# A change to a kernel

A Trainium2 kernel in Tile. Each change is traced through the code before it is run; then its result is given, and at the end why.

## The inputs

From the reference program:

~~~python
D_MODEL = 2048
BATCH = 1
SEQ = 512
DEPTH = 2
N_MIXERS = 2
GRID_W = 64
N_META = 16
NORM_EPS = 1e-6
ATTN_HEADS = 16
ATTN_KV_HEADS = 8
ATTN_GROUP = ATTN_HEADS // ATTN_KV_HEADS
ATTN_HEAD_DIM = 128
ATTN_WIDTH = ATTN_HEADS * ATTN_HEAD_DIM
ATTN_KV_WIDTH = ATTN_KV_HEADS * ATTN_HEAD_DIM
ATTN_IN = 2 * ATTN_WIDTH + 2 * ATTN_KV_WIDTH
Q_BLOCK = 128
ROPE_THETA = 10000.0
ROPE_AXIS_DIM = ATTN_HEAD_DIM // 2
GLA_HEADS = 4
GLA_KEY_DIM = D_MODEL // 2
GLA_VALUE_DIM = D_MODEL
GLA_HEAD_K = GLA_KEY_DIM // GLA_HEADS
GLA_HEAD_V = GLA_VALUE_DIM // GLA_HEADS
GLA_GATE_RANK = 16
GLA_GATE_NORMALIZER = 16.0
GLA_CHUNK = 64
GLA_IN = 2 * GLA_KEY_DIM + 2 * GLA_VALUE_DIM + 2 * GLA_GATE_RANK
N_ATTN_LAYERS = (DEPTH + 1) // 2
N_GLA_LAYERS = DEPTH // 2
kernel_name = "hybrid_attn_gla_interleaved_encoder"
_drawn_inputs = setup_inputs
def setup_inputs(seed: int = 0) -> dict:
    key = jax.random.key(seed)
    ks = jax.random.split(key, 13)
    f32 = jnp.float32
    nrm = lambda k, shape, scale: jax.random.normal(k, shape, f32) * scale
    return {
        "x": nrm(ks[0], (BATCH, SEQ, D_MODEL), 1.0),
        "meta_tokens": nrm(ks[1], (N_META, D_MODEL), 1.0),
        "pre_norm": 1.0 + nrm(ks[2], (DEPTH, D_MODEL), 0.02),
        "post_norm": 1.0 + nrm(ks[3], (DEPTH, D_MODEL), 0.02),
        "attn_w_in": nrm(ks[4], (N_ATTN_LAYERS, D_MODEL, ATTN_IN), D_MODEL ** -0.5),
        "attn_q_norm": 1.0 + nrm(ks[5], (N_ATTN_LAYERS, ATTN_HEAD_DIM), 0.02),
        "attn_k_norm": 1.0 + nrm(ks[6], (N_ATTN_LAYERS, ATTN_HEAD_DIM), 0.02),
        "attn_w_out": nrm(ks[7], (N_ATTN_LAYERS, ATTN_WIDTH, D_MODEL), ATTN_WIDTH ** -0.5),
        "gla_w_in": nrm(ks[8], (N_GLA_LAYERS, D_MODEL, GLA_IN), D_MODEL ** -0.5),
        "gla_gk_up": nrm(ks[9], (N_GLA_LAYERS, 2, GLA_GATE_RANK, GLA_KEY_DIM), GLA_GATE_RANK ** -0.5),
        "gla_gk_bias": nrm(ks[10], (N_GLA_LAYERS, 2, GLA_KEY_DIM), 0.1),
        "gla_o_norm": 1.0 + nrm(ks[11], (N_GLA_LAYERS, GLA_HEAD_V), 0.02),
        "gla_w_out": nrm(ks[12], (N_GLA_LAYERS, GLA_VALUE_DIM, D_MODEL), GLA_VALUE_DIM ** -0.5),
    }
def setup_inputs(seed=0):
    import zlib
    import numpy as np
    out = dict(_drawn_inputs(seed))
    spreads = {}
    factors = {'attn_k_norm': 2.782, 'gla_o_norm': 4.811}
    for name, (base, spread) in spreads.items():
        noise = np.random.default_rng([zlib.crc32(name.encode()), seed]).standard_normal(out[name].shape)
        drawn = base * np.exp(spread * noise) if base else spread * noise
        out[name] = __import__('jax').numpy.asarray(drawn.astype(out[name].dtype))
    for name, factor in factors.items():
        out[name] = (out[name] * factor).astype(out[name].dtype)
    return out
~~~

## The kernel

This version passes the check below. Parts that the changes do not touch are left out, as marked.

~~~python
import heapq
from itertools import chain
from contextlib import ExitStack
import concourse.bass as bass
import concourse.tile as tile
from concourse import bass_utils, mybir
from concourse.masks import make_identity
from concourse._compat import with_exitstack
F32 = mybir.dt.float32
F32R = mybir.dt.float32r
I32 = mybir.dt.int32
AF = mybir.ActivationFunctionType
ALU = mybir.AluOpType
AX = mybir.AxisListType
PSUM = bass.MemoryType.PSUM
DRAM = bass.MemoryType.DRAM
P = 128
D = 2048
KT = D // P
SEQ = 512
META = 16
T = SEQ + META
HALF = T // 2
EPS = 1e-6
HALVES = ((0, HALF), (HALF, T))
REAL = ((0, SEQ),)
HEADS = 16
KV = 8
# ... lines 29 to 35 stand in the diff
    def after(self, dt, fn):
        self.n += 1
        heapq.heappush(self.heap, (self.t + dt, self.n, fn))
    def pop(self):
        t, _, fn = heapq.heappop(self.heap)
        self.t = max(self.t, t)
        fn()
    def step(self, cost):
        end = self.t + cost
        while self.heap and self.heap[0][0] <= end:
            self.pop()
        self.t = max(self.t, end)
    def drive(self, gen):
        h = {"done": False}
        def go():
            try:
                dt = next(gen)
            except StopIteration:
                h["done"] = True
                return
            self.after(dt, go)
        self.after(0.0, go)
        return h
    def finish(self, *hs):
        while not all(h["done"] for h in hs):
# ... lines 61 to 66 left out
    ctx: ExitStack,
    tc: tile.TileContext,
    x, meta_tokens, pre_norm, post_norm, attn_w_in, attn_q_norm, attn_k_norm, attn_w_out,
    gla_w_in, gla_gk_up, gla_gk_bias, gla_o_norm, gla_w_out, rope_cos, rope_sin, out,
):
    nc = tc.nc
    V, A, G, PE = nc.vector, nc.scalar, nc.gpsimd, nc.tensor
    clk = Clock()
    def pool(stack, name, bufs=1, **kw):
        return stack.enter_context(tc.tile_pool(name=name, bufs=bufs, reuse_waits="tile", **kw))
    const = pool(ctx, "const")
    scratch = pool(ctx, "scratch", space=DRAM)
    upool = pool(ctx, "upool")
    wpool = pool(ctx, "wpool", 3)
    ps_p = pool(ctx, "ps_p", 3, space=PSUM)
# ... lines 82 to 88 stand in the diff
    with tc.high_priority():
        A.preload_act_table_set("natural_log_exp_and_others")
    ident = const.tile([P, P], F32, name="ident")
    make_identity(nc, ident)
    ones = const.tile([P, P], F32, name="ones")
    V.memset(ones, 1.0)
    ones_r = const.tile([P, P], F32R, name="ones_r")
    V.tensor_copy(ones_r, ones)
    cols = const.tile([P, P], F32, name="cols")
    def col(i):
        return cols[:, i:i + 1]
    PRE, POST, BIAS, ONORM, QN, KN = 0, 32, 64, 80, 84, 85
    uh = upool.tile([P, KT, T], F32R, name="uh")
    ul = upool.tile([P, KT, T], F32R, name="ul")
    def split(hi, lo, src):
        A.copy(hi, src)
        V.tensor_tensor(lo, src, hi.bitcast(F32), op=ALU.subtract)
    def rsqrt_inplace(t):
        A.activation(t, t, AF.Ln)
        A.activation(t, t, AF.Exp, scale=-0.5)
    def sigmoid(o, g):
        A.activation(o, g, AF.Exp, scale=-1.0)
        A.activation(o, o, AF.Ln, bias=1.0)
        A.activation(o, o, AF.Exp, scale=-1.0)
    def weights(src, ahead=AHEAD, queue=nc.sync, own=None):
        n = src.shape[-1]
        with tc.high_priority(ahead):
            raw = wpool.tile([P, 1024], F32, tag="wraw", name="wraw", bufs=2)
# ... lines 117 to 121 left out
    def three(ps, wh, wl, k, a, b, first, last):
        PE.matmul(ps, wh, uh[:, k, a:b], start=first, stop=False)
        PE.matmul(ps, wh, ul[:, k, a:b], start=False, stop=False)
        PE.matmul(ps, wl, uh[:, k, a:b], start=False, stop=last)
    def project(src, c0, parts, evac, last_k=None, ws=None):
        ws = ws or [weights(src[:, k0:k0 + 8, c0:c0 + P]) for k0 in (0, 8)]
        for a, b in parts:
            ps = ps_p.tile([P, 512], F32, tag="pp", name="pp")[:, :b - a]
            for k in range(KT):
                wh, wl = ws[k // 8]
                three(ps, wh[:, k % 8], wl[:, k % 8], k, a, b, k == 0, k == KT - 1)
                clk.step(3 * (b - a + 7) / 2400)
                if last_k and (a, b) == parts[-1]:
                    last_k(k)
            evac(ps, a, b)
    def group(srcs, accs, extra, ahead=AHEAD, halves=0, units=None):
        units = units or {}
        order = [(k, p) for p in (0, 1) for k in range(halves)] + [(k, None) for k in range(halves, KT)]
        for k, part in order:
# ... lines 141 to 145 left out
            for ps, i, off, a, b in accs:
                if part is not None and (a, b) != HALVES[part]:
# ... lines 148 to 152 left out
    T1, T3, T4, T2 = range(0, 4 * HALF, HALF)
    KH = KT // 2
    def combine(th, tl, xs, raw=None, n_raw=0, pace=2.4):
# ... lines 156 to 161 left out
        for k in range(KH):
            x = xs[k % len(xs)]
            u = [t[:, k:k + KH + 1:KH].bitcast(F32) for t in (uh, ul)]
            if k >= n_raw:
                V.tensor_tensor(x.rearrange("p (j t) -> p j t", j=2), *u, op=ALU.add)
            q = x.rearrange("p (j t) -> p j t", j=4)
            V.tensor_tensor(q[:, 0:2], q[:, 1::2], q[:, 0:2], op=ALU.subtract)
            V.tensor_tensor(q[:, 3], q[:, 3], q[:, 0], op=ALU.subtract)
            V.tensor_tensor(q[:, 2], q[:, 2], q[:, 3], op=ALU.subtract)
            split(th[:, k], tl[:, k], x)
            load(k + len(xs))
            yield pace
    def seven(src, c, ys, th, tl, free, ps_x):
        def quarter(t, i, j):
            with tc.high_priority(AHEAD + 200):
                nc.sync.dma_start(out=t.rearrange("p (k n) -> p k n", n=P),
                                  in_=src[:, j * KH:(j + 1) * KH, c + i * P:c + (i + 1) * P])
            return t
        def parts(raw):
            with tc.high_priority(AHEAD):
                hi = wpool.tile([P, 1024], F32R, tag="whi", name="whi")
                lo = wpool.tile([P, 1024], F32R, tag="wlo", name="wlo")
# ... lines 184 to 190 stand in the diff
                ps = ps_x.tile([P, 512], F32, tag="x", name="px")[:, :HALF]
            bh, bl = b
            for k in range(KH):
                PE.matmul(ps, w[0][:, k], bh[:, k], start=k == 0 and not more, stop=False, skip_group_check=more)
                PE.matmul(ps, w[0][:, k], bl[:, k], start=False, stop=False, skip_group_check=more)
                PE.matmul(ps, w[1][:, k], bh[:, k], start=False, stop=k == KH - 1,
                          skip_group_check=more)
                clk.step(3 * (HALF + 7) / 2400)
            return ps
        def add(o, ps, y):
            with tc.high_priority(AHEAD + 100):
                V.tensor_tensor(o, ps, y, op=ALU.add)
        def of_u(j, n):
            a, b = HALVES[n]
            return [t[:, j * KH:(j + 1) * KH, a:b] for t in (uh, ul)]
        def of_t(o):
            return [t[:, :, o:o + HALF] for t in (th, tl)]
        a11, a21, a22, s, a12, spare = free
        for t, i, j in ((a11, 0, 0), (a12, 0, 1), (a21, 1, 0), (a22, 1, 1)):
            quarter(t, i, j)
        y1, y2 = ys
        l, r = slice(0, HALF), slice(HALF, T)
        w1 = parts(a11)
        w6 = parts(a12)
        sums(s, a21, a22, ALU.add)
        sums(a21, a11, a21)
        sums(a11, s, a11)
        w2 = parts(a11)
        p1 = ps_p.tile([P, 512], F32, tag="pp", name="pp")[:, :HALF]
        product(w1, of_u(0, 0), p1)
        A.copy(y1[:, l], p1)
        add(y1[:, l], product(w6, of_u(1, 0)), y1[:, l])
        product(w2, of_t(T2), p1, True)
        A.copy(y1[:, r], p1)
        p5 = product(parts(s), of_t(T1))
        A.copy(y2[:, r], p5)
        sums(a11, a12, a11)
        product(parts(a21), of_t(T3), p1, True)
        add(y2[:, r], p1, y2[:, r])
        product(parts(a11), of_u(1, 1), p5, True)
        add(y1[:, r], p5, y1[:, r])
        product(parts(a22), of_t(T4), p1, True)
        A.copy(y2[:, l], p1)
        return [spare, a21, a12, a11, s, a22]
    w_in0 = attn_w_in[0].rearrange("(k p) n -> p k n", p=P)
# ... lines 236 to 238 left out
    TOK = [(t, t * P, P if t < 4 else META) for t in range(5)]
# ... lines 240 to 243 left out
    erow = c0.tile([P, T], F32, name="erow")
    rcol = c0.tile([P, 5], F32, name="rcol")
    def take(wcol):
        qws.append(qws.pop(0))
# ... lines 248 to 253 left out
    def rotate(qw, qs):
# ... lines 255 to 257 left out
        G.tensor_tensor(qw, qw, cos, op=ALU.mult)
        G.tensor_tensor(qs, qs, sin, op=ALU.mult)
        G.tensor_tensor(qw, qw, qs, op=ALU.add)
    def rope(qw, sq, outs, steps):
        rotate(qw, wk.tile([P, T], F32, tag="qs", name="qs"))
        sh = wk.tile([P, T], F32R, tag="sh", name="sh", bufs=1)
        sl = wk.tile([P, T], F32R, tag="sl", name="sl", bufs=1)
        split(sh, sl, sq)
        f = sq
        def sums(a, b):
# ... lines 268 to 270 left out
            with tc.high_priority(AHEAD):
                V.scalar_tensor_tensor(f[:, a:b], ps, 1.0 / P, erow[:, a:b], op0=ALU.mult, op1=ALU.add)
        def late():
# ... lines 274 to 277 left out
        for step, part in zip(steps, HALVES):
            clk.after(step, lambda part=part: sums(*part))
        clk.after(steps[2], late)
    def qk_tiles(p, n):
        kh, kl = [p.tile([P, T], F32R, name=f"k{w}{n}") for w in "hl"]
        qh, ql = [p.tile([P, 2 * T], F32R, name=f"q{w}{n}") for w in "hl"]
        outs = ([(kh, kl, 0, T)], [(qh[:, :T], ql[:, :T], 0, T)],
                [(qh[:, Q1:], ql[:, Q1:], 0, SEQ), (qh[:, T:Q1], ql[:, T:Q1], SEQ, T)])
        return (qh, ql, kh, kl), outs
    Q1 = T + META
    qws = [c0.tile([P, T], F32, name=f"qw{i}") for i in range(3)]
    vt = c0.tile([P, T], F32, name="vt")
# ... lines 290 to 293 left out
    ps_t = pool(st, "ps_t", 2, space=PSUM)
    rows = sp.tile([P, P], F32, name="rows")
    rows0 = sp.tile([KT, P], F32, name="rows0")
    G.memset(rows, 0.0)
    nc.sync.dma_start(out=rows0, in_=pre_norm[0].rearrange("(r p) -> r p", p=P))
    xt = sp.tile([P, 4, D], F32, name="xt")
    xm = sp.tile([META, D], F32, name="xm")
# ... lines 301 to 304 left out
    raw0, raw1 = [wpool.tile([P, 1024], F32, tag="wraw", name="wraw", bufs=2) for _ in range(2)]
    unit0 = {(i, 0): [wpool.tile([P, 1024], F32R, tag=t, name=t) for t in ("whi", "wlo")] for i in range(2)}
    def load_w(i, k, m, queue=nc.sync):
        raw, c, n = ((raw0, 2048, P), (raw1, 0, 256))[i]
        queue.dma_start(out=raw[:, k * n:(k + m) * n].rearrange("p (k n) -> p k n", n=n),
                        in_=w_in0[:, k:k + m, c:c + n])
    def split_w(i, k, m):
# ... lines 312 to 314 left out
        if i and k == 0:
            G.tensor_copy(hi, raw[:, c])
            G.tensor_tensor(lo, raw[:, c], hi.bitcast(F32), op=ALU.subtract)
# ... lines 318 to 329 left out
    warm = ps_t.tile([P, 512], F32, tag="t", name="warm")
    for _ in range(13):
        PE.matmul(warm[:, :P], ones_r, ones_r, start=True, stop=True)
    accs, banks = [], []
    for i, (si, off) in enumerate(((0, 0), (1, 0), (1, P))):
        for j, (a, b) in enumerate(HALVES):
# ... lines 336 to 341 left out
            accs.append((ps, si, off, a, b))
            banks.append((i, ps, a, b))
    with tc.high_priority():
        ct = accs[-1][0]
        PE.transpose(ct[:, :KT], rows0, ident[:KT, :KT])
        pre0 = sp.tile([P, KT], F32, name="pre0")
        A.copy(pre0, ct[:, :KT])
# ... lines 349 to 354 left out
    def meta():
        mt = ps_t.tile([P, 512], F32, tag="t", name="mt")[:, :KT * META].rearrange("p (k m) -> p k m", m=META)
        for k in range(KT):
            PE.transpose(mt[:, k], xm[:, k * P:(k + 1) * P], ident[:META, :META])
        h0m = sp.tile([P, KT, META], F32, name="h0m")
        V.tensor_copy(h0m, mt)
        nc.gpsimd.dma_start(out=h0_d[:, :, SEQ:].rearrange("k p m -> p k m"), in_=h0m)
        um = sp.tile([P, KT, META], F32, name="um")
        V.tensor_tensor(um, h0m, pre0.unsqueeze(2).broadcast_to([P, KT, META]), op=ALU.mult)
# ... lines 364 to 367 left out
    def start_k(k):
        pt = ps_t.tile([P, 512], F32, tag="t", name="pt")
        for t in range(4):
            PE.transpose(pt[:, t * P:(t + 1) * P], xs[t][:, k * P:(k + 1) * P], ident)
# ... lines 372 to 374 left out
        h0 = s2.tile([P, SEQ], F32, tag="h0", name="h0", bufs=6)
        A.copy(h0, pt)
        nc.gpsimd.dma_start(out=h0_d[k][:, :SEQ], in_=h0)
        if k >= 4 and todo:
            square(*todo.pop(0), pt)
        if k >= 8 and todo:
            square(*todo.pop(0), None)
    todo = [(q, t) for q in range(4) for t in range(5)]
    def square(q, t, pt):
        n, c = TOK[t][2], q * 512
        xq, total = xs[t][:, c:c + 512], ssq[:n, t, q:q + 1]
        if pt is not None:
            A.activation(pt[:n], xq, AF.Square, accum_out=total)
        else:
            junk = s2.tile([P, 512], F32, tag="junk", name="junk", bufs=1)[:n]
# ... lines 390 to 409 left out
    group([(w_in0, 2048, P), (w_in0, 0, 256)], accs, start, 0, halves=3,
          units={(i, 0): [t.rearrange("p (k n) -> p k n", n=n) for t in unit0[i, 0]] for i, n in ((0, P), (1, 256))})
    ct = ps_t.tile([P, 512], F32, tag="t", name="ct")
    PE.transpose(ct[:, :P], rows, ident)
    V.tensor_copy(cols, ct[:, :P])
    V.tensor_scalar(col(QN), col(QN), SCALE, None, op0=ALU.mult)
    for i, ps, a, b in banks:
        A.copy(qws[i][:, a:b], ps)
    V.reduce_sum(ss, ssq, axis=AX.X)
    V.tensor_scalar(ss, ss, 1.0 / D, EPS, op0=ALU.mult, op1=ALU.add)
    V.tensor_copy(rcol, ss)
    rsqrt_inplace(rcol)
    mrow = [ps_t.tile([P, 512], F32, tag="t", name="mrow") for _ in range(2)]
    for t, c, n in TOK:
        dg = s2.tile([P, P], F32, tag="dg", name="dg", bufs=5)
        V.tensor_scalar(dg, ident, ss[:, t:t + 1], None, op0=ALU.mult)
        PE.matmul(mrow[0][:, c:c + n] if t < 4 else mrow[1][:, :n], ones, dg[:, :n], start=True, stop=True)
    V.tensor_copy(rrow[:, :SEQ], mrow[0])
    V.tensor_copy(rrow[:, SEQ:], mrow[1][:, :META])
    V.tensor_scalar(erow, rrow, EPS, None, op0=ALU.mult)
# ... lines 430 to 436 left out
    th, tl = [ta.tile([P, KH, 4 * HALF], F32R, name=f"t0{w}") for w in "hl"]
    quarters = [ta.tile([P, 4 * HALF], F32, name=f"x0{i}") for i in range(4)]
    yp = pool(la, "yp0")
    fr = pool(la, "fr0")
    ps_t = pool(ps0, "ps_t0", 2, space=PSUM)
    ps_x = pool(la, "ps_x0", 3, space=PSUM)
    def first_group():
        for qw, w in zip(qws, (KN, QN, QN)):
# ... lines 445 to 447 left out
            for a, b in HALVES:
                parts = fr.tile([P, 2, HALF], F32R, tag="qs", name="shl")
                sh, sl = parts[:, 0], parts[:, 1]
                split(sh, sl, sq[:, a:b])
                yield 4.4
                ps = ps_t.tile([P, 512], F32, tag="t", name="ssq")[:, :HALF]
                PE.matmul(ps, ones_r, sh, start=True, stop=False)
                PE.matmul(ps, ones_r, sl, start=False, stop=True)
                V.scalar_tensor_tensor(sq[:, a:b], ps, 1.0 / P, erow[:, a:b], op0=ALU.mult, op1=ALU.add)
                yield 0.2
            rotate(qw, fr.tile([P, T], F32, tag="qs", name="qs"))
            rsqrt_inplace(sq)
            yield 9.4
            V.tensor_tensor(qw, qw, sq, op=ALU.mult)
            yield 0.4
    def y_tiles():
        return [yp.tile([P, T], F32, tag=f"y{i}", name=f"y{i}") for i in range(2)]
    built = clk.drive(combine(th, tl, quarters))
    for h in range(3):
        y = yp.tile([P, T], F32, tag=f"y{h % 2}", name="y")
        project(w_in0, 4096 + h * P, HALVES, lambda ps, a, b: A.copy(y[:, a:b], ps))
        nc.gpsimd.dma_start(out=g_d[h], in_=y)
        if h == 1:
# ... lines 471 to 485 stand in the diff
    ps_s = pool(ps0, "ps_s", space=PSUM)
    ps_o = pool(ps0, "ps_o", space=PSUM)
    wk = pool(l0, "wk0", 2)
    pk = pool(l0, "pk0")
    qks = [qk_tiles(pk, i) for i in range(2)]
    for qw, outs in zip(qws, qks[0][1]):
        for hi, lo, a, b in outs:
            split(hi, lo, qw[:, a:b])
# ... lines 494 to 513 stand in the diff
                PE.transpose(ps[:, t * P:(t + 1) * P], vt[:, t * P:(t + 1) * P], ident)
            for t in range(4):
                pst = ps[:, t * P:(t + 1) * P]
                A.activation(vh[:, t, :], pst, AF.Copy, scale=rcol[:, t:t + 1])
                V.scalar_tensor_tensor(vl[:, t, :], pst, rcol[:, t:t + 1], vh[:, t, :].bitcast(F32),
                                       op0=ALU.mult, op1=ALU.subtract)
            pm = ps_t.tile([P, 512], F32, tag="t", name="vpm")[:META, :P]
            PE.transpose(pm, vt[:, SEQ:T], ident)
            rm = rcol[:META, 4:5]
            A.activation(vm[0:META], pm, AF.Copy, scale=rm)
# ... lines 524 to 548 stand in the diff
            nc.gpsimd.dma_start(out=og_d[h], in_=og)
    def silu(gr):
        gs = wa.tile([P, T], F32, tag="gs", name="gs", bufs=2)
        sigmoid(gs, gr)
        G.tensor_tensor(gs, gs, gr, op=ALU.mult)
        return gs
    def gate(h, last_k=None):
        gr = wa.tile([P, T], F32, tag="gr", name="gr", bufs=2)
# ... lines 557 to 563 stand in the diff
            PE.matmul(s[:, i], ql, kh[:, a:b], start=False, stop=False)
            PE.matmul(s[:, i], qh, kl[:, a:b], start=False, stop=True)
        mx = wa.tile([P, 1], F32, tag="mx", name="mx")[:n]
        sm = wa.tile([P, 1], F32, tag="sm", name="sm")[:n]
        V.reduce_max(mx, s, axis=AX.XY, negate=True)
# ... lines 569 to 585 stand in the diff
            A.copy(pmt[:, c:c + m], pm[:, qc:qc + m])
            V.tensor_tensor(pmt[64:, c:c + m], pm[64:, qc:qc + m], pmt[64:, c:c + m].bitcast(F32), op=ALU.subtract)
    def p_tiles():
        ph = wa.tile([P, 4, 272], F32R, tag="ph", name="ph")
# ... lines 590 to 596 stand in the diff
        for t in range(4):
            PE.matmul(o, vh[:, t, :], ph[:, t, :n], start=(t == 0), stop=False)
# ... lines 599 to 634 stand in the diff
    qk, vv = qks[0][0], values(0)
# ... lines 636 to 644 stand in the diff
            nxt = qkv(g + 1)
# ... lines 646 to 652 stand in the diff
        if g + 1 < KV:
            clk.finish(att, stored)
            qk, vv = nxt
            held = o_sb
    clk.finish(stored)
    last_gs = [gate(14)]
    slots = qws + [vt] + [wk.tile([P, T], F32, tag=tag, name="ogr") for tag in ("qs", "sq")]
    NS = len(slots)
    def load_og(k):
        if k < 14:
            nc.sync.dma_start(out=slots[k % NS], in_=og_d[k])
    def reload(k):
        if k < 14:
            og = slots[k % NS]
        else:
            if k == 14:
                clk.finish(att)
            og = o_sb[k - 14]
# ... lines 671 to 676 left out
    last_gs.append(gate(15, lambda k: reload(k - 10) if 10 <= k < 10 + EARLY else None))
    accs0, banks0 = [], []
    for m in range(2):
        for j, (a, b) in enumerate(HALVES):
            ps = (ps_t.tile([P, 512], F32, tag="t", name="po") if m and j else
                  ps_p.tile([P, 512], F32, tag="pp", name="pp"))[:, :b - a]
            accs0.append((ps, 0, m * P, a, b))
            banks0.append((m, ps, a, b))
    group([(w_out0, 0, 256)], accs0, lambda k, _: reload(k) if k >= EARLY else None)
# ... lines 686 to 691 left out
    G.memset(ups.bitcast(F32), 0.0)
    la = ExitStack()
    yp = pool(la, "yp", 2)
    quarters = [yp.tile([P, 4 * HALF], F32, name=f"x{i}", bufs=1) for i in range(2)]
    acc = yp.tile([P, T], F32, name="acc", bufs=1)
    sx = ExitStack()
    xp = pool(sx, "xp")
    th, tl = [xp.tile([P, KH, 4 * HALF], F32R, name=f"s{w}") for w in "hl"]
    xs = quarters + [xp.tile([P, 4 * HALF], F32, name=f"xs{i}") for i in range(2)]
    def y_tile(i):
        return yp.tile([P, T], F32, tag=f"y{i}", name=f"y{i}")
    def outgoing(m, y, a, b):
        if m == 0:
            A.activation(acc[:, a:b], y[:, a:b], AF.Square)
        else:
            sq = xp.tile([P, T], F32, tag="sq", name="sq", bufs=2)[:, :b - a]
            A.activation(sq, y[:, a:b], AF.Square)
            G.tensor_tensor(acc[:, a:b], acc[:, a:b], sq, op=ALU.add)
        if b == T:
            nc.gpsimd.dma_start(out=y_d[m], in_=y)
    ys = [y_tile(i) for i in range(2)]
    for m, ps, a, b in banks0:
        A.copy(ys[m][:, a:b], ps)
        outgoing(m, ys[m], a, b)
    ps0.close()
    ps_x = pool(sx, "ps_x2", 4, space=PSUM)
    built = clk.drive(combine(th, tl, xs, og_d, 6, 3.0))
    for m in range(2, 5):
        y = y_tile(m % 2)
        def plain(ps, a, b):
            A.copy(y[:, a:b], ps)
            outgoing(m, y, a, b)
        project(w_out0, m * P, HALVES, plain)
    clk.finish(built)
    free = [wpool.tile([P, 1024], F32, tag="wraw", name="wraw", bufs=2) for _ in range(2)]
    free += [q[:, :1024] for q in xs]
    for m in range(5, KT - 3, 2):
        ys = [y_tile(i) for i in range(2)]
        free = seven(w_out0, m * P, ys, th, tl, free, ps_x)
        for i in range(2):
            outgoing(m + i, ys[i], 0, T)
# ... lines 733 to 735 left out
    t2 = pool(tr, "t2", 2)
    hs = [tp.tile([P, T], F32, name=f"h{k}") for k in range(KT)]
    for m in range(KT - 3):
        clk.after(6.0 + 1.25 * m, lambda m=m: nc.gpsimd.dma_start(out=hs[m], in_=y_d[m]))
# ... lines 740 to 743 left out
    G.memset(wl.bitcast(F32), 0.0)
    for d in range(2):
        split(wl[:, :, d * 32:d * 32 + 16], wl[:, :, 64 + d * 32:80 + d * 32], wr[:, :, d * 16:d * 16 + 16])
    for t in lrs:
        G.memset(t.bitcast(F32), 0.0)
    fold = tp.tile([P, 64], F32, name="fold")
    for r in (0, 64):
        V.tensor_copy(fold[r:r + 64], ident[r:r + 64, r:r + 64])
    def squares(m, ps, a, b):
        A.copy(hs[m][:, a:b], ps)
        sq = t2.tile([P, HALF], F32, tag="sq", name="sq")
        A.activation(sq, ps, AF.Square)
        if m < KT - 1:
            G.tensor_tensor(acc[:, a:b], acc[:, a:b], sq, op=ALU.add)
        return sq
    ps_g = pool(tr, "ps_g1", space=PSUM)
    ps_t = pool(tr, "ps_t1", space=PSUM)
    def mean_rsqrt(row, parts, a, b):
        ps = ps_t.tile([P, 512], F32, tag="t", name="ssq")[:, :b - a]
        for i, p in enumerate(parts):
            PE.matmul(ps, ones, p, start=(i == 0), stop=(i == len(parts) - 1))
        V.tensor_scalar(row[:, a:b], ps, 1.0 / D, EPS, op0=ALU.mult, op1=ALU.add)
        rsqrt_inplace(row[:, a:b])
    rings = [q[:, i * HALF:(i + 1) * HALF] for q in quarters for i in range(4)]
    def ring():
        rings.append(rings.pop(0))
        return rings[-1]
    def residual(k, a, b):
# ... lines 772 to 775 left out
        V.tensor_tensor(h, h, h0, op=ALU.add)
        A.activation(hi, h, AF.Copy, scale=col(PRE + KT + k))
        V.scalar_tensor_tensor(ul[:, k, a:b], h, col(PRE + KT + k), hi.bitcast(F32), op0=ALU.mult, op1=ALU.subtract)
    accs1, banks1 = [], []
    for i in range(2):
        for a, b in HALVES:
            ps = ps_g.tile([P, 512], F32, name=f"g{i}{a}")[:, :b - a]
            accs1.append((ps, 0, i * P, a, b))
            banks1.append((i, ps, a, b))
    plr = [(ps_p.tile([P, 512], F32, tag="pp", name="plr")[:, :b - a], a, b) for a, b in HALVES]
    def low_products():
        for k, part in behind:
            for ps, a, b in plr[slice(None) if part is None else slice(part, part + 1)]:
# ... lines 789 to 792 left out
    def low_rank(k, part):
        ahead(1)
        low_products()
        behind.append((k, part))
        if part != 0 and k % 4 == 3:
            for i, t in enumerate((2, 3, 4)):
                clk.after(1.2 + 0.8 * i, lambda t=t: token_major(k - 3, t))
    s1 = tp.tile([P, 5, 4], F32, name="s1")
    V.memset(s1, 1.0)
    def token_major(k, t):
        _, c, n = TOK[t]
        turn[0] += 1
        ps = (ps_p.tile([P, 512], F32, tag="pp", name="ht") if turn[0] % 2 and spare[0] else
              ps_t.tile([P, 512], F32, tag="t", name="ht"))[:n]
        for j in range(4):
            PE.transpose(ps[:, j * P:(j + 1) * P], hs[k + j][:, c:c + n], ident)
        hb = t2.tile([P, 512], F32, tag="hb", name="hb", bufs=4)[:n]
        A.activation(hb, ps, AF.Square, accum_out=s1[:n, t, k // 4:k // 4 + 1])
        if t < 4:
            A.copy(hb, ps)
            nc.gpsimd.dma_start(out=h1_d[t][:, k * P:(k + 4) * P], in_=hb)
    turn, spare = [0], [True]
    def evac(ps, a, b):
        sq = squares(m, ps, a, b)
        if m == KT - 1:
            if a == 0:
                clk.after(3.5, lambda: mean_rsqrt(r0, [acc[:, a:b], sq], a, b))
                clk.after(5.0, lambda: side.append(clk.drive(residuals())))
            else:
                clk.after(3.2, lambda: mean_rsqrt(r0, [acc[:, a:b], sq], a, b))
    TAIL, NB = 3, 10
    side = []
    tasks = [(k, a, b) for a, b in HALVES for k in range(KT)]
    def ahead(n):
        for _ in range(n):
            if tasks:
                residual(*tasks.pop(0))
    def residuals():
        for k in range(KT):
            ahead(1)
            yield 0.6
            if k % 4 == 3:
                for t in range(2):
                    clk.after(3.2 + t, lambda k=k, t=t: token_major(k - 3, t))
            yield 0.6
    own = [None] * 3 + [[tp.tile([P, 1024], F32R, name=f"own{i}{w}") for w in "hl"] for i in range(3)]
    kept = {}
    for part in HALVES:
        for m in range(KT - TAIL, KT):
# ... lines 842 to 844 left out
            project(w_out0, m * P, (part,), evac, ws=kept[m])
# ... lines 846 to 849 left out
    def y_tiles():
        return [yp.tile([P, T], F32, tag=f"y{i}", name=f"y{i}") for i in range(2)]
    ys = y_tiles()
    for i, ps, a, b in banks1:
        A.copy(ys[i][:, a:b], ps)
    lt = r0
    def second_norm():
        V.reduce_sum(r1col, s1, axis=AX.X)
        V.tensor_scalar(r1col, r1col, 1.0 / D, EPS, op0=ALU.mult, op1=ALU.add)
        rsqrt_inplace(r1col)
        rows4 = ps_t.tile([P, 512], F32, tag="t", name="mrow")
        for t, c, n in TOK:
            dg = ring()[:, :P]
            V.tensor_scalar(dg, ident, r1col[:, t:t + 1], None, op0=ALU.mult)
            ps = rows4[:, c:c + n] if t < 4 else ps_p.tile([P, 512], F32, tag="pp", name="mrow")[:, :n]
            PE.matmul(ps, ones, dg[:, :n], start=True, stop=True)
        A.copy(r1row[:, :SEQ], rows4)
        A.copy(r1row[:, SEQ:], ps)
        for ps, a, b in plr:
            V.tensor_tensor(lt[:, a:b], ps, r1row[:, a:b], op=ALU.mult)
    def to_dram(n, c, scale, parts):
        y = yp.tile([P, T], F32, tag=f"y{n % 2}", name="y")
# ... lines 872 to 875 left out
        project(w_in1, c, parts, evac)
    clk.after(5.0, second_norm)
    to_dram(0, 1024, 1.0, HALVES)
    for a, b in HALVES:
        ps = ps_t.tile([P, 512], F32, tag="t", name="lrf")[:64, :b - a]
        PE.matmul(ps, fold, lt[:, a:b], start=True, stop=True)
        for d in range(2):
            pd, t = ps[d * 32:d * 32 + 16], lrs[d]
            A.copy(t[0:16, a:b], pd)
            A.copy(t[32:48, a:b], pd)
# ... lines 886 to 890 left out
    ps_x = pool(la, "ps_x1", 3, space=PSUM)
    th, tl = [ta.tile([P, KH, 4 * HALF], F32R, name=f"t{w}") for w in "hl"]
    quarters += [ta.tile([P, 4 * HALF], F32, name=f"x{i}") for i in range(2, 4)]
    def up_rows(h, ur):
        ur = ur.rearrange("p (d n) -> p d n", d=2)
        nc.sync.dma_start(out=ur, in_=gla_gk_up[0, :, :, h * 256:(h + 1) * 256].rearrange("d r n -> r d n"))
        yield 4.0
        A.copy(ups[0:16], ur)
        A.copy(ups[64:80], ur)
        V.tensor_tensor(ups[32:48], ur, ups[0:16].bitcast(F32), op=ALU.subtract)
    def token_rows(ys, vc):
        c = slice(vc * P, (vc + 2) * P)
        for ts in ((0, 1), (2, 3), (4,)):
            yield 3.2
            ps = ps_v.tile([P, 512], F32, tag="v", name="vps")
            for n, t in enumerate(ts):
                _, a, m = TOK[t]
                for i in range(2):
                    PE.transpose(ps[:m, (2 * n + i) * P:(2 * n + i + 1) * P], ys[i][:, a:a + m], ident)
            for n, t in enumerate(ts):
                m = TOK[t][2]
                st = sa.tile([P, 256], F32, tag="st", name="st", bufs=4)[:m]
                A.activation(st, ps[:m, n * 256:(n + 1) * 256], AF.Copy, scale=r1col[:m, t:t + 1])
                nc.gpsimd.dma_start(out=v_d[t][:m, c], in_=st)
    built = clk.drive(combine(th, tl, quarters))
    clk.drive(up_rows(0, sa.tile([16, SEQ], F32, name="ur", bufs=1)))
    clk.drive(token_rows(ys, 0))
    to_dram(1, 1024 + P, 1.0, HALVES)
# ... lines 919 to 921 left out
    free = [wpool.tile([P, 1024], F32, tag="wraw", name="wraw", bufs=2) for _ in range(2)]
    free += [q[:, :1024] for q in quarters]
    for vc in range(2, 14, 2):
        ys = y_tiles()
        free = seven(w_in1, 2048 + vc * P, ys, th, tl, free, ps_x)
        clk.drive(token_rows(ys, vc))
# ... lines 928 to 939 left out
    G.affine_select(out=mask_f, in_=ones, pattern=[[1, P]], compare_op=ALU.is_ge, fill=0.0, base=0, channel_multiplier=-1)
    G.affine_select(out=mask_b, in_=ones, pattern=[[-1, P]], compare_op=ALU.is_gt, fill=0.0, base=0, channel_multiplier=1)
# ... lines 942 to 948 left out
    for t in am + [vm]:
        G.memset(t.bitcast(F32), 0.0)
# ... lines 951 to 956 left out
    gs = cg.tile([P, 4, SEQ], F32, name="gs")
# ... lines 958 to 961 left out
    def gates(h):
        if h:
            yield from up_rows(h, g2.tile([P, SEQ], F32, tag="gr", name="ur", bufs=1)[:16])
        yield 2.0
        one = ones[:, 0:1].broadcast_to([P, SEQ])
        for d in range(2):
            parts = HALVES if d == 0 else REAL
            n = T if d == 0 else SEQ
            for i in range(2):
                z = g2.tile([P, T], F32, tag="vt" if h == d == 0 else "z", name="z", bufs=1)[:, :n]
                e = g2.tile([P, T], F32, tag="e", name="e", bufs=1)[:, :n]
                for a, b in parts:
                    ps = ps_m.tile([P, 512], F32, tag="m", name="pz")[:, :b - a]
                    PE.matmul(ps, ups[:, d, i * P:(i + 1) * P], lrs[d][:, a:b], start=True, stop=True)
                    A.activation(z[:, a:b], ps, AF.Identity, bias=col(BIAS + d * 8 + h * 2 + i))
                    yield 1.8 if h else 2.5
                A.activation(e, z, AF.Abs)
                A.activation(e, e, AF.Exp, scale=-1.0)
                A.activation(e, e, AF.Ln, bias=1.0)
                V.scalar_tensor_tensor(z, z, 0.0, e, op0=ALU.min, op1=ALU.subtract)
                if d == 0:
                    V.tensor_tensor_scan(bf[:, i, :SEQ], one, z[:, :SEQ], 0.0, op0=ALU.mult, op1=ALU.add)
                    V.tensor_tensor_scan(bf[:, i, SEQ:], one[:, :META], z[:, SEQ:], 0.0, op0=ALU.mult, op1=ALU.add)
                else:
                    V.tensor_tensor_scan(bb[:, i, 1:], one[:, 1:], z[:, :SEQ - 1], 0.0, op0=ALU.mult, op1=ALU.add)
                yield 2.0
# ... lines 988 to 993 left out
    def decayed(src, b, cc, j, sgn, c, n, what):
        full = {"q": 256, "k": P, "km": META}[what]
        e = g2.tile([P, 2, full], F32, tag=f"e{what}", name=f"e{what}", bufs=3 if what == "q" else 2)[:, :, :n]
        if cc is None:
            A.activation(e, b[:, :, c:c + n], AF.Exp, scale=sgn / 16.0)
        else:
            for i in range(2):
                A.activation(e[:, i], b[:, i, c:c + n], AF.Exp, scale=sgn / 16.0,
                             bias=cc[:, i, j, 1:2] if sgn > 0 else cc[:, i, j, 0:1])
# ... lines 1003 to 1012 left out
    def scores(h, slot):
        kf = kfs[h % 2]
        todo = []
        for half in range(2):
            i0 = half * 256
            todo.append((half, "m", 4, i0, 256, True))
            for j in range(4):
                f, b = i0 + 256 > j * P, (j + 1) * P > i0
                lo_i = max(i0, j * P)
                if f:
                    todo.append((half, "f", j, lo_i, i0 + 256 - lo_i, not b))
                if b:
                    todo.append((half, "b", j, i0, min(i0 + 256, (j + 1) * P) - i0, True))
        prev, pend = None, {}
        for item in todo + [None]:
            if item is not None:
                half, d, j, c, n, last = item
                if d == "m":
                    made = (decayed(kf, bf, cf, 4, -1.0, SEQ, META, "km"), decayed(qf, bf, None, 4, 1.0, c, n, "q"))
                    yield 1.5
# ... lines 1033 to 1036 left out
            yield slot / 2
            if prev is not None:
                (half_, d_, j_, c_, n_, last_), (kk, qq) = prev
                if d_ == "m":
                    ps = ps_s.tile([P, 512], F32, tag="s", name="sm")[:META, :256]
                    matmuls(ps, kk, qq)
                    A.copy(am[half_][0:META], ps)
                    A.copy(am[half_][32:32 + META], ps)
                    V.tensor_tensor(am[half_][64:64 + META], ps, am[half_][0:META].bitcast(F32), op=ALU.subtract)
                else:
                    ps = ps_s.tile([P, 512], F32, tag="s", name="ss")[:, c_ - 256 * half_:c_ - 256 * half_ + n_]
                    matmuls(ps, kk, qq)
                    pend[d_] = ps
                    if last_:
                        f, b = pend.pop("f", None), pend.pop("b", None)
                        src = f if b is None else b
                        if f is not None and b is not None:
                            at = g2.tile([P, 256], F32, tag="at", name="at", bufs=1)
                            if j_ * P == 256 * half_:
                                A.copy(at, f)
                                V.copy_predicated(at[:, :P], mask_b.bitcast(I32), b)
                            else:
                                A.copy(at, b)
# ... lines 1060 to 1062 left out
            yield slot / 2
            prev = (item, made) if item is not None else None
    def outputs(h, slot):
        for half in range(2):
            i0 = half * 256
            ogs = [g2.tile([P, 2, 256], F32, tag="eq", name="og", bufs=3) for _ in range(2)]
            acc = g2.tile([P, 512], F32, tag="acc", name="acc", bufs=1)
            for d2 in range(2):
                o = ps_o.tile([P, 2, 256], F32, tag="o", name="o")
                for dd in range(2):
# ... lines 1073 to 1078 left out
                    if dd == 0:
                        yield slot / 2
# ... lines 1081 to 1083 left out
                else:
                    sq = g2.tile([P, T], F32, tag="e", name="sq", bufs=1)[:, :512]
                    A.activation(sq, of, AF.Square)
                    V.tensor_tensor(acc, acc, sq, op=ALU.add)
                V.tensor_tensor(ogs[d2], o, gs[:, 2 * d2:2 * d2 + 2, i0:i0 + 256], op=ALU.mult)
# ... lines 1089 to 1104 left out
    def value_tile(h, i):
        vt = g2.tile([P, T], F32, tag="vt", name="vt", bufs=1)
        project(w_in1, 2048 + h * 512 + i * P, HALVES, lambda ps, a, b: A.copy(vt[:, a:b], ps))
        dv = slice(i * P, (i + 1) * P)
        def late():
# ... lines 1110 to 1117 left out
        def later():
            pm = ps_m.tile([P, 512], F32, tag="m", name="vpm")[:META, :P]
# ... lines 1120 to 1127 left out
    def load_v(h):
# ... lines 1129 to 1133 left out
        for t in range(0, 5, ts):
            m = TOK[t][2]
            vt = g2.tile([P, T], F32, tag="vt", name="vt", bufs=1)
            if t < 4:
                vt = vt[:, :512].rearrange("p (t n) -> p t n", t=ts)
                nc.gpsimd.dma_start(out=vt, in_=v_d[t:t + ts, :, c].rearrange("t p n -> p t n"))
            else:
                vt = vt[:m, :n]
# ... lines 1142 to 1189 left out
    have, done = [False] * G_HEADS, [False] * G_HEADS
    sc = clk.drive(heads())
    for h in range(G_HEADS):
# ... lines 1193 to 1206 left out
        for i in range(1 if h == 1 else 0, 4):
            if h == G_HEADS - 1 and i == 3:
                clk.finish(sc)
                slots1 = [kf[:, i, :SEQ] for kf in kfs for i in range(2)] + [qf[:, 0], qf[:, 1]]
                slots1.append(g2.tile([P, T], F32, tag="z", name="ogr", bufs=1)[:, :SEQ])
                slots1.append(g2.tile([P, T], F32, tag="vt", name="ogr", bufs=1)[:, :SEQ])
# ... lines 1213 to 1242 left out
    banks.append(ps_s.tile([P, 512], F32, tag="s", name="pf"))
# ... lines 1244 to 1258 left out
        A.activation(junk, ps, AF.Square, accum_out=ss[:, t, n:n + 1])
# ... lines 1260 to 1265 left out
        A.activation(r, r, AF.Ln, scale=1.0 / D, bias=eps)
        A.activation(r, r, AF.Exp, scale=-0.5)
# ... lines 1268 to 1271 left out
    for t, ps in enumerate(banks):
# ... lines 1273 to 1284 left out
def _rope_tables():
    import numpy as np
    pos = np.arange(SEQ)
    inv = np.float32(10000.0) ** (-np.arange(0, 64, 2, dtype=np.float32) / np.float32(64))
# ... lines 1289 to 1294 left out
def kernel(**inputs):
# ... lines 1296 to 1304 left out
    for name, a in given:
        arrays[f"in_{name}_dram"] = a
        args.append(nc.dram_tensor(f"in_{name}_dram", a.shape, _mybir.dt.from_np(a.dtype), kind="ExternalInput").ap())
    for i, (shape, dtype) in enumerate(_OUTS):
        dt = _mybir.dt.from_np(_np.dtype(dtype))
        args.append(nc.dram_tensor(f"out_{i}_dram", shape, dt, kind="ExternalOutput").ap())
# ... lines 1311 to 1314 left out
~~~

## The check

Each version is built for the chip and then run in the instruction-level simulator with its race detector on. The run must end, and the outputs must be finite and agree with the reference within bounds. A version can fail by a data race, a semaphore race, a deadlock, NaN or inf, wrong values, a read of memory that it has not written, or a refusal by the build. The simulator fills memory that was never written with NaN and refuses most reads of bytes that still belong to an earlier tile. Tile gives a tile its slot at its first write; tiles of one tag take their slots in the order in which the code first writes them, while other ready work may be reordered; a deadlock over slots is found when the kernel is built. The race detector takes semaphore waits and drains, with what follows from them, as order. Queue order serves between TensorE's matmuls and transposes, except in the row-tile case below; on another engine it does not order a compute instruction's write after an earlier compute instruction's read, whatever the distance. It also counts as data races, when nothing orders them, two engines on one PSUM bank and 32-partition quadrant, reads included; two matmuls from different row tiles of one tiling mode into one bank and quadrant; and two Pool instructions in which different Q7 cores both read or both write the same 16 partitions, the cores being counted from each operand's start partition. A wait on an engine's compute instruction covers its earlier compute instructions. Most reads of SBUF or PSUM bytes last written under another tensor's name are refused, padding included.

## Change 1, to the kernel above

~~~diff
--- before.py
+++ after.py
@@ -29,7 +29,7 @@
 G_HEADS = 4
 SCALE = 128 ** -0.5
 AHEAD = 400
-SLOTS = (3.6, 3.4, 3.8, 3.8, 3.8, 3.8, 3.8, 3.5)
+SLOTS = (2.9,) * 7 + (3.2,)
 class Clock:
     def __init__(self):
         self.t, self.n, self.heap = 0.0, 0, []
@@ -82,7 +82,8 @@
     h0_d = scratch.tile([KT, P, T], F32, name="h0_d")
     og_d = scratch.tile([KT, P, T], F32, name="og_d")
     h1_d = scratch.tile([4, P, D], F32, name="h1_d")
-    g_d = scratch.tile([13, P, T], F32, name="g_d")
+    g_d = scratch.tile([21, P, T], F32, name="g_d")
+    r_d = scratch.tile([KV, 2, T], F32, name="r_d")
     kq_d = scratch.tile([4, P, T], F32, name="kq_d")
     v_d = scratch.tile([5, P, D], F32, name="v_d")
     y_d = scratch.tile([13, P, T], F32, name="y_d")
@@ -184,7 +185,7 @@
                 split(hi, lo, raw)
             return [t.rearrange("p (k n) -> p k n", n=P) for t in (hi, lo)]
         def sums(o, a, b, op=ALU.subtract):
-            with tc.high_priority(AHEAD):
+            with tc.high_priority(90):
                 V.tensor_tensor(o, a, b, op=op)
         def product(w, b, ps=None, more=False):
             if ps is None:
@@ -471,15 +472,18 @@
             nc.gpsimd.dma_start(out=cos, in_=rope_cos)
             nc.gpsimd.dma_start(out=sin, in_=rope_sin)
     project(w_in0, 3072, HALVES, lambda ps, a, b: A.copy(vt[:, a:b], ps))
+    y = yp.tile([P, T], F32, tag="y1", name="y")
+    project(w_in0, 3072 + P, HALVES, lambda ps, a, b: A.copy(y[:, a:b], ps))
+    nc.gpsimd.dma_start(out=g_d[14], in_=y)
     clk.finish(built)
     free = [wpool.tile([P, 1024], F32, tag="wraw", name="wraw", bufs=2) for _ in range(2)]
     free += [q[:, :1024] for q in quarters]
     first = clk.drive(first_group())
-    for h in range(3, 13, 2):
+    for c, n in [(4096 + h * P, h) for h in range(3, 13, 2)] + [(3072 + g * P, 13 + g) for g in (2, 4, 6)]:
         ys = y_tiles()
-        free = seven(w_in0, 4096 + h * P, ys, th, tl, free, ps_x)
+        free = seven(w_in0, c, ys, th, tl, free, ps_x)
         for i in range(2):
-            nc.gpsimd.dma_start(out=g_d[h + i], in_=ys[i])
+            nc.gpsimd.dma_start(out=g_d[n + i], in_=ys[i])
     clk.finish(first)
     clk.flush()
     la.close()
@@ -494,20 +498,25 @@
     pb = pool(l0, "pb0")
     wa = pool(l0, "wa0", 2)
     NP = 3
-    REP = 80
-    pn_bufs = [pb.tile([P, T + 96], F32, name=f"pn{i}") for i in range(NP)]
+    REP = 96
+    pn_bufs = [pb.tile([P, SEQ + 96], F32, name=f"pn{i}") for i in range(NP)]
     for t in pn_bufs:
         G.memset(t, 0.0)
     vm_bufs = [pb.tile([REP, P], F32R, name=f"vm{i}") for i in range(2)]
     for t in vm_bufs:
         G.memset(t.bitcast(F32), 0.0)
+    sel = qks[0][0][2][:REP, :P]
+    def make_sel():
+        pick = erow[:REP, :1]
+        V.tensor_tensor(pick, ident[:REP, META:META + 1], ident[:REP, 64 + META:65 + META], op=ALU.add)
+        V.tensor_scalar(sel, ones[:REP], pick, None, op0=ALU.mult)
     n_pn = [0]
     def values(g):
         vh = wa.tile([P, 4, P], F32R, tag="vh", name="vh")
         vl = wa.tile([P, 4, P], F32R, tag="vl", name="vl")
         vm = vm_bufs[g % 2]
         if g:
-            project(w_in0, 3072 + g * P, HALVES, lambda ps, a, b: A.copy(vt[:, a:b], ps))
+            clk.after(4.0, lambda: nc.sync.dma_start(out=vt, in_=g_d[13 + g]))
         def late():
             ps = ps_t.tile([P, 512], F32, tag="t", name="vps")
             for t in range(4):
@@ -524,25 +533,40 @@
             A.activation(vm[64:64 + META], pm, AF.Copy, scale=rm)
             V.scalar_tensor_tensor(vm[32:32 + META], pm, rm, vm[0:META].bitcast(F32),
                                    op0=ALU.mult, op1=ALU.subtract)
-        clk.after(1.2 if g else 2.0, late)
+        clk.after(13.0 if g else 2.0, late)
         return vh, vl, vm
     def qkv(g):
         qk, outs = qks[g % 2]
-        vv = values(g) if g == 1 else None
+        vv = values(g)
         for i, c in enumerate((2048 + g * P, 2 * g * P, (2 * g + 1) * P)):
             qw, sq, evac = take(col(KN if i == 0 else QN))
             project(w_in0, c, HALVES, evac)
             rope(qw, sq, outs[i], (4.0, 8.8, 9.8))
-        return qk, vv or values(g)
+        return qk, vv
+    def inverse(h):
+        rb = wa.tile([P, T], F32, tag="rb", name="rb", bufs=1)
+        nc.sync.dma_start(out=rb, in_=r_d[h // 2, h % 2:h % 2 + 1, :].broadcast_to([P, T]))
+        return rb
+    def divided(gs, rb):
+        by = gs[:, :SEQ].rearrange("p (t q) -> p t q", t=4)
+        G.tensor_tensor(by, by, rb[:, :SEQ].rearrange("p (q t) -> p t q", t=4), op=ALU.mult)
+        G.tensor_tensor(gs[:, SEQ:], gs[:, SEQ:], rb[:, SEQ:], op=ALU.mult)
+    def inverses(g, rs):
+        nc.sync.dma_start(out=r_d[g, :, :SEQ].rearrange("a (p t) -> p a t", t=4),
+                          in_=rs[:, :8].rearrange("p (a t) -> p a t", a=2))
+        for a in range(2):
+            nc.sync.dma_start(out=r_d[g, a, SEQ:].unsqueeze(1), in_=rs[a * META:(a + 1) * META, 8:9])
     def stored_gates(hs, held):
         grs = [wa.tile([P, T], F32, tag="gr", name="gr") for _ in hs]
         for gr, h in zip(grs, hs):
             nc.sync.dma_start(out=gr, in_=g_d[h])
         yield 6.0
         for gr, h in zip(grs, hs):
+            rb = inverse(h)
             yield 5.0
             V.tensor_tensor(gr, gr, rrow, op=ALU.mult)
             gs = silu(gr)
+            divided(gs, rb)
             yield 4.0
             og = held[h % 2]
             V.tensor_tensor(og, og, gs, op=ALU.mult)
@@ -557,7 +581,7 @@
         project(w_in0, 4096 + h * P, HALVES,
                 lambda ps, a, b: V.tensor_tensor(gr[:, a:b], ps, rrow[:, a:b], op=ALU.mult), last_k)
         return silu(gr)
-    def softmax(n, qh, ql, kh, kl):
+    def softmax(n, qh, ql, kh, kl, inv):
         s = ps_s.tile([P, 2, 512], F32, tag="s", name="s")[:n, :, :HALF]
         for i, (a, b) in enumerate(HALVES):
             PE.matmul(s[:, i], qh, kh[:, a:b], start=True, stop=False)
@@ -569,17 +593,19 @@
         pn = pn_bufs[n_pn[0] % NP][:n]
         n_pn[0] += 1
         A.activation(pn[:, :T].rearrange("p (a b) -> p a b", a=2), s, AF.Exp, bias=mx, accum_out=sm)
-        V.reciprocal(sm, sm)
-        V.tensor_scalar(pn[:, :SEQ], pn[:, :SEQ], sm, None, op0=ALU.mult)
-        V.tensor_scalar(pn[:, T:].rearrange("p (r m) -> p r m", r=3)[:, :, :META],
-                        pn[:, SEQ:T].unsqueeze(1).broadcast_to([n, 3, META]), sm, None, op0=ALU.mult)
+        tail = pn[:, SEQ:].rearrange("p (r m) -> p r m", r=3)
+        A.activation(tail[:, 1:, :META], s[:, 1, HALF - META:].unsqueeze(1).broadcast_to([n, 2, META]), AF.Exp, bias=mx)
+        if inv is None:
+            V.reciprocal(tail[:, ::2, META], sm.broadcast_to([n, 2]))
+        else:
+            V.reciprocal(inv[:n], sm)
         return pn
     def transposed(pn, n, puts):
         pt = ps_t.tile([P, 512], F32, tag="t", name="pT").rearrange("p (t q) -> p t q", t=4)
         for t in range(4):
             PE.transpose(pt[:, t, :n], pn[:, t * P:(t + 1) * P], ident[:n, :n])
         pm = ps_t.tile([P, 512], F32, tag="t", name="pTm")[:REP]
-        PE.transpose(pm[:, :n], pn[:, T:T + REP], ident[:n, :n])
+        PE.transpose(pm[:, :n], pn[:, SEQ:], ident[:n, :n])
         for (ph, pl, pmt), qc, c, m in puts:
             A.copy(ph[:, :, c:c + m], pt[:, :, qc:qc + m])
             V.tensor_tensor(pl[:, :, c:c + m], pt[:, :, qc:qc + m], ph[:, :, c:c + m].bitcast(F32), op=ALU.subtract)
@@ -590,7 +616,7 @@
         pl = wa.tile([P, 4, 272], F32R, tag="pl", name="pl")
         pmt = wa.tile([REP, 272], F32R, tag="pmt", name="pmt")
         return ph, pl, pmt
-    def weighted(pts, c, n, vv, o_sb):
+    def weighted(pts, c, n, vv, o_sb, divide):
         ph, pl, pmt = pts
         vh, vl, vm = vv
         o = ps_o.tile([P, 512], F32, tag="o", name="o")[:, :n]
@@ -599,36 +625,48 @@
             PE.matmul(o, vh[:, t, :], pl[:, t, :n], start=False, stop=False)
             PE.matmul(o, vl[:, t, :], ph[:, t, :n], start=False, stop=False)
         PE.matmul(o, vm, pmt[:, :n], start=False, stop=True)
-        A.copy(o_sb[:, c:c + n], o)
-    def attention(qk, vv, o_sb, slot):
+        if not divide:
+            A.copy(o_sb[:, c:c + n], o)
+            return
+        sums = ps_t.tile([P, 512], F32, tag="t", name="sums")[:, :n]
+        PE.matmul(sums, sel, pmt[:, :n], start=True, stop=True)
+        A.copy(o_sb[:, c:c + n], sums)
+        V.tensor_tensor(o_sb[:, c:c + n], o, o_sb[:, c:c + n], op=ALU.mult)
+    def attention(g, qk, vv, o_sb, slot):
         qh, ql, kh, kl = qk
         q0 = (0, Q1)
-        todo = []
-        for a in range(2):
-            pts = [None]
-            todo += [(P, q0[a] + t * P, [(pts, 0, t * P, P)], [(pts, 0, 256, a)] if t else [], t == 0)
-                     for t in range(2)]
-        late = [[None], [None]]
-        todo.append((2 * META, SEQ, [(late[a], a * META, 256, META) for a in range(2)], [], True))
-        for a in range(2):
-            todo += [(P, q0[a] + 256 + t * P, [(late[a], 0, t * P, P)], [(late[a], 256, 272, a)] if t else [], False)
-                     for t in range(2)]
+        last = g == KV - 1
+        rs = None if last else wa.tile([P, 9], F32, tag="rs", name="rs")
+        early, late = [[[None], [None]] for _ in range(2)]
+        def tile_of(a, t):
+            cell, end = (late, 272) if t > 1 else (early, 256)
+            t2 = t % 2
+            done = t2 and not (t > 1 and a == 0)
+            return (P, q0[a] + t * P, [(cell[a], 0, t2 * P, P)], [(cell[a], end - 256, end, a)] if done else [],
+                    [] if t2 else [cell[a]], a * 4 + t)
+        todo = [tile_of(0, t) for t in range(4)]
+        todo.append((2 * META, SEQ, [(late[a], a * META, 256, META) for a in range(2)], [(late[0], 256, 272, 0)],
+                     [late[1]], 8))
+        first = tile_of(1, 2)
+        todo += [first[:4] + ([],) + first[5:], tile_of(1, 3), tile_of(1, 0), tile_of(1, 1)]
         prev = None
         for item in todo + [None]:
             if item is not None:
-                n, c, puts, ends, fresh = item
-                pn = softmax(n, qh[:, c:c + n], ql[:, c:c + n], kh, kl)
+                n, c, puts, ends, fresh, i = item
+                pn = softmax(n, qh[:, c:c + n], ql[:, c:c + n], kh, kl, None if last else rs[:, i:i + 1])
             yield slot / 2
             if prev is not None:
-                n_, _, puts_, ends_, fresh_ = prev[0]
-                if fresh_:
-                    for cell, *_ in puts_:
-                        cell[0] = p_tiles()
+                n_, _, puts_, ends_, fresh_, _ = prev[0]
+                for cell in fresh_:
+                    cell[0] = p_tiles()
                 transposed(prev[1], n_, [(cell[0], qc, cc, m) for cell, qc, cc, m in puts_])
                 for cell, cc, m, a in ends_:
-                    clk.after(slot * 1.1, lambda cell=cell, cc=cc, m=m, a=a: weighted(cell[0], cc, m, vv, o_sb[a]))
+                    clk.after(slot * 1.1, lambda cell=cell, cc=cc, m=m, a=a:
+                              weighted(cell[0], cc, m, vv, o_sb[a], last))
             yield slot / 2
             prev = (item, pn) if item is not None else None
+        if not last:
+            inverses(g, rs)
         yield 0.0
     def o_tiles():
         return [wa.tile([P, T], F32, tag="o", name="o_sb", bufs=4) for _ in range(2)]
@@ -636,9 +674,9 @@
     held = None
     for g in range(KV):
         o_sb = o_tiles()
-        att = attention(qk, vv, o_sb, SLOTS[g])
-        lead = iter({0: [3.0], 1: [6.0]}.get(g, []))
-        att = clk.drive(chain(lead, att))
+        if g == KV - 1:
+            clk.after(10.5, make_sel)
+        att = clk.drive(chain(iter([3.0]), attention(g, qk, vv, o_sb, SLOTS[g])))
         gates = [] if g == 0 else [2 * g - 2, 2 * g - 1]
         stored = clk.drive(stored_gates([h for h in gates if h < 13], held))
         if g + 1 < KV:
@@ -646,7 +684,9 @@
         for h in gates:
             if h < 13:
                 continue
+            rb = inverse(h)
             gs = gate(h)
+            divided(gs, rb)
             og = held[h % 2]
             V.tensor_tensor(og, og, gs, op=ALU.mult)
             nc.gpsimd.dma_start(out=og_d[h], in_=og)
~~~

### Trace

**Step 1. The hunks in order.**
- `SLOTS`: attention pace becomes 2.9, with 3.2 for the last group.
- Scratch: `g_d` grows from 13 to 21 rows, and `r_d` `[8, 2, 528]` is new in DRAM.
- `sums` in `seven`: priority 90 instead of `AHEAD`.
- Value projections 1 to 7 move before the attention loop, into `g_d[14..20]`, through tag `y1` and `seven`.
- `pn_bufs` become 608 wide, `REP` is 96, `sel` aliases `kh` of `qks[0]`, and `make_sel` uses `erow`.
- `values` loads `vt` by DMA at 4.0; `late` runs at 13.0.
- `inverse`, `divided`, `inverses`: new tags `rb` (bufs 1) and `rs` (bufs 2), and DMAs to and from `r_d`.
- `softmax` no longer normalises; reciprocals go to `rs` or to the tail of `pn`.
- `transposed` takes `pn[:, SEQ:]`.
- `weighted` gains a `divide` branch with a `t` bank.
- `attention` gets a new tile order and new `ends` tuples.
- The main loop schedules `make_sel` and a lead of 3.0 for every group.

**Step 2. Stored value rows.** `seven` runs for `(3072 + g * P, 13 + g)` with g = 2, 4, 6 and stores rows 15,16, then 17,18, then 19,20. Group 1 goes to `g_d[14]`. The load reads `g_d[13 + g]`, so g = 1 reads 14 and g = 7 reads 20. Row 20 is the last of 21. Row 13 is never read, because `h < 13` guards the gates. Does the `vt` load overtake its earlier reader? `late` of `values(0)` is at 2.0 and the load for g = 1 at 4.0. Later groups are about 32 apart (three projections of 2·16·3·271/2400 = 10.8), and 13.0 falls well inside. Tile orders the rest from tile accesses.

**Step 3. The tail of `pn`.** `pn[:, :T]` writes columns 0..527. `tail` is columns 512..607 as three blocks of 32. Block 0 holds the meta probabilities at 512..527; the new `A.activation` fills columns 544..559 and 576..591. `tail[:, ::2, META]` is columns 528 and 592, shape `[n, 2]`, matching `sm.broadcast_to([n, 2])`. The remaining columns keep the memset zeros. After the transpose the rows are 0..15, 16, 32..47, 64..79 and 80. `vm` rows 16 and 80 stay zero from its memset, so the reciprocal rows add nothing to `o`. `pick` is 1 at rows 16 and 80, where `pmt` holds the high part and the residual, so `sel` sums them to the reciprocal. The arithmetic agrees.

**Step 4. `sel` and `erow`.** `sel` lies in `qks[0]`, and group 7 reads `qks[1]`. `make_sel` is at 10.5 after the start of group 7. The first `weighted` there is at 3.0 + 2·3.2 + 1.6 + 3.5 = 14.5, so `sel` is written first. Are there late readers of `erow`? The last `rope` of `qkv(7)` schedules its sums no later than 8.8, before 10.5. In the divide branch `o` is the only PSUM input of the `V.tensor_tensor`; `o_sb` is SBUF, and the PSUM page allows one PSUM tensor input.

**Step 5. Inverses.** `r_d[g, a, p*4+t] = rs[p, a*4+t]`. In `divided`, `by[t, q]` is token t·128+q and the `rb` view is index q·4+t, so the two match. Meta rows `rs[a*16:(a+1)*16, 8]` go to columns 512..527. All nine columns are written: indices 0..7 for 128 rows, index 8 for 32. Could `rb` with one slot deadlock in group 7? `rb` of head 13 is written first, that of head 12 at 6.0. Head 13 frees its slot at `divided`, which needs `gate(13)`. `gs` and `gr` have two slots each, so nothing printed there waits for head 12's `rb`.

**Step 6. Space.** Bytes per partition in the attention phase, assuming `cos`, `sin` and `rrow` are full rows:
- `uh`/`ul` 67584, `wpool` 32768, `const` 2048;
- eight rows of 528 with `rcol`, 16916; `pk` 25344; `wk` 12672; `pb` 8320;
- `wa` 46872: `vh`/`vl` 8192, `ph`/`pl` 17408, `pmt` 2176, `gs` and `gr` 8448, `o` 8448, `mx`/`sm` 16, `rb` 2112, `rs` 72.

The total is 212524 against about 212,800. It fits by about 300 bytes before small padding. Some allocation lines are left out, so the total is not firm.

**Step 7. Attention order and `ends`.** `tile_of(a, t)` sets `cell, end = (late, 272) if t > 1 else (early, 256)` and builds `(cell[a], end - 256, end, a)`. The consumer unpacks `for cell, cc, m, a in ends_` and calls `weighted(cell[0], cc, m, ...)`, whose signature is `weighted(pts, c, n, ...)`: `c` is the start column in `o_sb`, `n` the width.
- Tiles (0,0), (0,1): end = 256, tuple (early[0], 0, 256, 0), giving `o_sb[0]` columns 0..255.
- Tile (0,3): `done` is false for a = 0. The meta item carries `(late[0], 256, 272, 0)`, giving columns 256..527. Head 0 is complete.
- Tile (1,3): `done` is `1 and not (True and False)`, which is true. The tuple is (late[1], 272 − 256, 272, 1) = (late[1], 16, 272, 1).
- Tile (1,1): (early[1], 0, 256, 1), giving columns 0..255.

Does 16 land where the late block belongs? The removed code had `(late[a], 256, 272, a)` for both heads, and the meta entry still has 256. With c = 16, `A.copy(o_sb[:, c:c + n], o)` writes columns 16..287 of `o_sb[1]`. Tile (1,1) then covers 0..255. Columns 256..287 hold outputs of other tokens, and columns 288..527 are written by nobody.

**Step 8. Following it to the reader.** `o_tiles` gives new tiles of tag `o`; nothing clears them. In iteration 1, `stored_gates([0, 1], held)` reaches h = 1 and runs `V.tensor_tensor(og, og, gs, op=ALU.mult)` with `og = held[1]`, all 528 columns. This is group 0's second tile, among the first four of tag `o`, so its slot has had no earlier `o` tile. Columns 288..527 there are bytes never written, or bytes last written under a tile of a closed pool such as those closed by `la.close()`. Either way the simulator refuses the read. No schedule changes this, since no instruction writes those columns.

**Step 9. Remaining slot order.** `ph`, `pl` and `pmt` have two slots. early[0] is consumed at 1.1 slots after item 1, before item 3; late[1] starts at item 4, after early[0] is free. No cycle shows here.

**Step 10. Weighing.** The arithmetic of the deferred division, the selector and the stored values close. The `end - 256` start column for the late tile of head 1 does not: it leaves 240 columns of every odd head unwritten, and the gate product of head 1 reads them. Misplaced values in 256..287 are a fault too, but the unwritten read is met at the same instruction, long before outputs are compared. The forecast is a failure by a read of unwritten or foreign bytes, certain on every schedule.

Verdict before the run: it reads memory that it has not written, or goes out of bounds (chance of passing: 3 in 100).

### Result

The version read memory that it had not written, or went out of bounds.

~~~text
RuntimeError: Attempt to read data for sbuf tensor o_sb_3267 (id: 275) accessed memory that's potentially conflicting with
  - t0l_751 (line 438, id: 78)
~~~

## Trying a fix

Steps 7 and 8 found this fault: `o_sb_3267` is the head-1 tile whose late block starts at 16, and `t0l_751` is the closed-pool tile still under its unwritten columns. A repair can set the start column separately from the width, at `tile_of`; the meta entry is already right.

~~~diff
--- before.py
+++ after.py
@@ -640,8 +640,8 @@
         early, late = [[[None], [None]] for _ in range(2)]
         def tile_of(a, t):
-            cell, end = (late, 272) if t > 1 else (early, 256)
+            cell, start, width = (late, 256, 272) if t > 1 else (early, 0, 256)
             t2 = t % 2
             done = t2 and not (t > 1 and a == 0)
-            return (P, q0[a] + t * P, [(cell[a], 0, t2 * P, P)], [(cell[a], end - 256, end, a)] if done else [],
+            return (P, q0[a] + t * P, [(cell[a], 0, t2 * P, P)], [(cell[a], start, width, a)] if done else [],
                     [] if t2 else [cell[a]], a * 4 + t)
         todo = [tile_of(0, t) for t in range(4)]
~~~

Both heads now get columns 0..255 from the early block and 256..527 from the late one, so every gate product reads written columns. Counts, space and slot order stay as they were. What may still show is a fault that the early stop hid, in the deferred reciprocals, the selector or the stored values; their indices agree when recounted, so a pass is likely. Chance of passing: 82 in 100.

The patched version passed the check.

The run confirms that starting the late blocks at 256 cures the fault; the patched version was not run on a chip. It adds no order and gives up no part of the change. "is the head-1 tile" and "closed-pool tile" are likely rather than shown: the message names no head, and the line that makes pool `ta` is left out. Another place to mend would be the consumer's call of `weighted`.

## Why change 1 failed

The rule that decides the case is the check's own: most reads of SBUF or PSUM bytes last written under another tensor's name are refused, this one among them. Before the change, the literals `(late[a], 256, 272, a)` for both heads, beside `(pts, 0, 256, a)`, made the two blocks cover all 528 columns.

By the code a chip would be harmed too: stale values in columns 288 to 527 and misplaced ones in 256 to 287 would go on to `og_d` (not run).

The trace in hindsight. Step 7 decided it by putting 16 into `weighted(pts, c, n, ...)`, and Step 8 carried it to the read in `stored_gates`; both hold. The space total in Step 6 rested on left-out lines and an assumption about `cos`, `sin` and `rrow`; the result shows at least that the build went through. Step 8 left open unwritten memory or another tile's bytes, and the message settles it as the latter. The misplaced values in 256 to 287 came from the same start column and are gone in the patched version, whose pass also agrees with the closing of the arithmetic in Steps 3 and 5.

To carry over. When a change computes where a piece of an output starts (here `end - 256`), evaluate the start and the width for every kind of piece and check that the written ranges cover every column that a later instruction reads.
